# A change to a kernel

A Trainium2 kernel in Tile for eight cores. Each change is traced through the code before it is run; then its result is given, and at the end why.

## The inputs

From the reference program:

~~~python
D_MODEL = 1024
BATCH = 1
SEQ = 512
DEPTH = 1
MEM_LEN = 256
N_BRANCH = 3
MIX_W = D_MODEL // 2
CONV_K = 3
SB_HEADS = 8
SB_HEAD_DIM = MIX_W // SB_HEADS
SB_BLOCK = 128
RET_HEADS = 4
RET_HEAD_DIM = MIX_W // RET_HEADS
RET_CHUNK = 128
XA_HEADS = 4
XA_HEAD_DIM = D_MODEL // XA_HEADS
D_FF = 4 * D_MODEL
ROPE_BASE = 10000.0
EPS = 1e-6
SPLIT_POINTS = tuple(MIX_W * i for i in range(1, 11))
IN_COLS = 10 * MIX_W + N_BRANCH * D_MODEL
kernel_name = "hybrid_gated_conv_stickbreak_retention_block"
_drawn_inputs = setup_float32
def setup_float32(seed: int = 0) -> dict:
    key = jax.random.key(0)
    ks = jax.random.split(key, 20)
    f32 = jnp.float32
    def nrm(k, shape, scale):
        return jax.random.normal(k, shape, f32) * scale
    return {
        "x": nrm(ks[0], (BATCH, SEQ, D_MODEL), 1.0),
        "mem": nrm(ks[1], (BATCH, MEM_LEN, D_MODEL), 1.0),
        "norm_mix_g": 1.0 + nrm(ks[2], (DEPTH, D_MODEL), 0.02),
        "w_in": nrm(ks[3], (DEPTH, D_MODEL, IN_COLS), D_MODEL ** -0.5),
        "b_gate": nrm(ks[4], (DEPTH, N_BRANCH, D_MODEL), 0.02),
        "conv_w": nrm(ks[5], (DEPTH, CONV_K, MIX_W), CONV_K ** -0.5),
        "conv_b": nrm(ks[6], (DEPTH, MIX_W), 0.02),
        "ret_norm_g": 1.0 + nrm(ks[7], (DEPTH, MIX_W), 0.02),
        "w_branch": nrm(ks[8], (DEPTH, N_BRANCH, MIX_W, D_MODEL), MIX_W ** -0.5),
        "w_o": nrm(ks[9], (DEPTH, D_MODEL, D_MODEL), D_MODEL ** -0.5),
        "norm_xa_g": 1.0 + nrm(ks[10], (DEPTH, D_MODEL), 0.02),
        "norm_mem_g": 1.0 + nrm(ks[11], (DEPTH, D_MODEL), 0.02),
        "w_xq": nrm(ks[12], (DEPTH, D_MODEL, D_MODEL), D_MODEL ** -0.5),
        "w_xkv": nrm(ks[13], (DEPTH, D_MODEL, 2 * D_MODEL), D_MODEL ** -0.5),
        "w_xo": nrm(ks[14], (DEPTH, D_MODEL, D_MODEL), D_MODEL ** -0.5),
        "norm_mlp_g": 1.0 + nrm(ks[15], (DEPTH, D_MODEL), 0.02),
        "w_up": nrm(ks[16], (DEPTH, D_MODEL, D_FF), D_MODEL ** -0.5),
        "w_down": nrm(ks[17], (DEPTH, D_FF, D_MODEL), D_FF ** -0.5),
        "final_g": 1.0 + nrm(ks[18], (D_MODEL,), 0.02),
    }
def setup_float32(seed=0):
    import zlib
    import numpy as np
    out = dict(_drawn_inputs(seed))
    spreads = {}
    factors = {'b_gate': 8.0,
     'conv_b': 5.815,
     'ret_norm_g': 8.0,
     'norm_xa_g': 8.0,
     'norm_mem_g': 8.0,
     'norm_mlp_g': 9.959,
     'final_g': 8.51}
    for name, (base, spread) in spreads.items():
        noise = np.random.default_rng([zlib.crc32(name.encode()), seed]).standard_normal(out[name].shape)
        drawn = base * np.exp(spread * noise) if base else spread * noise
        out[name] = __import__('jax').numpy.asarray(drawn.astype(out[name].dtype))
    for name, factor in factors.items():
        out[name] = (out[name] * factor).astype(out[name].dtype)
    return out
def setup_inputs():
    return {k: jnp.asarray(v).astype(jnp.bfloat16) for k, v in setup_float32(0).items()}
~~~

## The kernel

This version passes the check below.

~~~python
import math
import numpy as np
import ml_dtypes
import concourse.bass as bass
from concourse import mybir
BF = mybir.dt.bfloat16
FH = mybir.dt.float16
F32 = mybir.dt.float32
AF = mybir.ActivationFunctionType
ALU = mybir.AluOpType
AX = mybir.AxisListType
G8 = [list(range(8))]
EPS = 1e-6
bf16 = ml_dtypes.bfloat16
def input_shard_spec():
    c = ("core_a", "core_b", "hbm")
    return {"w_up": (None, None, c), "w_down": (None, c, None), "w_xkv": (None, None, c)}
def _consts():
    pos = np.arange(512, dtype=np.float64)
    inv = 10000.0 ** (-np.arange(0, 128, 2, dtype=np.float64) / 128)
    ang = pos[:, None] * inv[None, :]
    cos = np.concatenate([np.cos(ang).T, np.cos(ang).T], 0)
    sin = np.concatenate([np.sin(ang).T, np.sin(ang).T], 0)
    sc = np.zeros((8, 128, 5))
    for c in range(8):
        h, p = c // 2, c % 2
        lg = math.log1p(-(2.0 ** (-5.0 - h)))
        sc[c] = np.array([lg, 128 * p * lg, -128 * p * lg, -128 * p, 128 * p])
    return np.concatenate([cos, sin], 1).astype(np.float16), sc.astype(np.float32)
def kernel(tc, ins, outs):
    nc = tc.nc
    out = outs[0]
    mm = nc.tensor.matmul
    pid = nc.sync.partition_id()
    hd = nc.sync.snap(pid // 2)
    gpid = nc.gpsimd.partition_id()
    ghd = nc.gpsimd.snap(gpid // 2)
    gpar = nc.gpsimd.snap(gpid % 2)
    tpid = nc.tensor.partition_id()
    tpar = nc.tensor.snap(tpid % 2)
    tisv = nc.tensor.snap(tpid // 4)
    vpid = nc.vector.partition_id()
    vpar = nc.vector.snap(vpid % 2)
    def qblk(par, b):
        return bass.ds(par * 128, 128) if b == 0 else bass.ds(par * -128 + 384, 128)
    nc.scalar.preload_act_table_set("natural_log_exp_and_others")
    tabs_np, sc_np = _consts()
    tdram = nc.inline_tensor(tabs_np, name="rtab")
    sdram = nc.inline_tensor(sc_np, name="stab")
    sbuf = tc.sbuf_pool(name="sb", bufs=1)
    psum = tc.psum_pool(name="ps", bufs=7)
    psumj = tc.psum_pool(name="psj", bufs=1)
    wkp = tc.sbuf_pool(name="wk", bufs=2)
    with sbuf as sb, psum as pp, psumj as ppj, wkp as wk:
        def PS(dt=F32, shape=None):
            if dt == F32:
                return pp.tile(shape or [128, 512], F32, tag="ps", name="ps")
            return pp.tile(shape or [128, 1024], dt, tag="ps", name="psb")
        share = dict(wb01="w16a", wxo="w16a", wo="w16b", wmlp="w16b", ya0="wrg", ya1="zz",  mt="mxt", h3a0="xt0", h3a1="xt1", rd0="wg",
                     ball0="wrq", ball1="wrk", tm0="sp0", tm1="a0", tm2="sig")
        share.update(pd0="hT0", pd1="hT1", x2s="cv", x20="og", rd2="wcch", sq30="tab", sq31="dec", sq32="u", t30="vrt", pd2="wsqk", ya2="wsvcb", xg3="wkv", osq="qk", cch="kT", sig="sp0", x21="rsd")
        def T(name, shape, dt=FH):
            return sb.tile(shape, dt, name=name, tag=share.get(name, name))
        dma = nc.sync.dma_start
        E3 = {mybir.EngineType.PE, mybir.EngineType.Activation, mybir.EngineType.DVE, mybir.EngineType.SP}
        def load(tile_, src, n=1):
            k, d = src.shape[1], src.shape[2]
            for c in range(k):
                for e in range(n):
                    w = d // n
                    dma(out=tile_[:, c, e * w:e * w + w], in_=src[:, c, e * w:e * w + w])
        xts = [T(f"xt{q}", [128, 2, 1024], BF) for q in range(2)]
        xr = ins["x"][0].rearrange("(i p) d -> p i d", p=128)
        ct = T("ct", [128, 960], BF)
        vrg = T("vrg", [8, 128], BF)
        for i in range(4):
            dma(out=xts[i // 2][:, i % 2, :], in_=xr[:, i, :])
        nc.scalar.dma_start(out=vrg[:], in_=ins["norm_mix_g"].rearrange("o (k p) -> (o k) p", p=128))
        csc = T("csc", [128, 5], F32)
        nc.scalar.dma_start(out=csc[:], in_=sdram[bass.ds(nc.scalar.partition_id(), 1), :, :].rearrange("o p f -> (o p) f"))
        o = 0
        cdict = {}
        for nme, w in [("ident", 128), ("rot", 128), ("sel", 64), ("negl", 128), ("neg1", 128), ("one", 128), ("strict", 128), ("negbig", 128)]:
            cdict[nme] = ct[:, o:o + w]
            o += w
        ident, rot, sel, negl, neg1, one, strict, negbig = [cdict[k] for k in ("ident", "rot", "sel", "negl", "neg1", "one", "strict", "negbig")]
        nc.vector.memset(ct[:, 0:320], 0.0)
        def sel_(dst, base, cm, step, op, fill):
            nc.gpsimd.affine_select(out=dst, in_=dst, pattern=[[step, dst.shape[1]]], compare_op=op, fill=fill, base=base, channel_multiplier=cm)
        sel_(ident, 0, 1, -1, ALU.not_equal, 1.0)
        vrow = T("vrow", [48, 128], BF)
        nc.gpsimd.memset(vrow[:], 0.0)
        vd = nc.gpsimd.dma_start
        for n, nm in enumerate(["norm_mem_g", "norm_xa_g", "norm_mlp_g"]):
            vd(out=vrow[8 * n + 8:8 * n + 16, :], in_=ins[nm].rearrange("o (k p) -> (o k) p", p=128))
        vd(out=vrow[32:40, :], in_=ins["final_g"].rearrange("(k p) -> k p", p=128))
        vd(out=vrow[40:43, :], in_=ins["b_gate"][0].rearrange("n (t p) -> (n t) p", p=128)[bass.ds(gpid * 3, 3), :])
        vd(out=vrow[43:44, :], in_=ins["ret_norm_g"].rearrange("o (h p) -> (o h) p", p=128)[bass.ds(ghd, 1), :])
        vd(out=vrow[44:47, 64:128], in_=ins["conv_w"][0][:, bass.ds(gpid * 64, 64)])
        vd(out=vrow[47:48, 64:128], in_=ins["conv_b"][:, bass.ds(gpid * 64, 64)])
        wr = ins["w_in"][0].rearrange("(k p) f -> p k f", p=128)
        wg = T("wg", [128, 8, 384], BF)
        wrq = T("wrq", [128, 8, 128], BF)
        wrk = T("wrk", [128, 8, 128], BF)
        wrg = T("wrg", [128, 8, 128], BF)
        wrv = T("wrv", [128, 8, 128], BF)
        wsqk = T("wsqk", [128, 8, 128], BF)
        wcch = T("wcch", [128, 8, 128], BF)
        wsvcb = T("wsvcb", [128, 8, 128], BF)
        tab = T("tab", [128, 2, 512])
        dec = T("dec", [128, 768])
        dma(out=wsqk[:, :, 0:64], in_=wr[:, :, bass.ds(pid * 64 + 512 * 3, 64)])
        dma(out=wsqk[:, :, 64:128], in_=wr[:, :, bass.ds(pid * 64 + 512 * 4, 64)])
        dma(out=wsvcb[:, :, 0:64], in_=wr[:, :, bass.ds(pid * 64 + 512 * 5, 64)])
        dma(out=wsvcb[:, :, 64:128], in_=wr[:, :, bass.ds(pid * 64, 64)])
        dma(out=wrv[:], in_=wr[:, :, bass.ds(hd * 128 + 512 * 8, 128)])
        dma(out=wrq[:], in_=wr[:, :, bass.ds(hd * 128 + 512 * 6, 128)])
        dma(out=wrk[:], in_=wr[:, :, bass.ds(hd * 128 + 512 * 7, 128)])
        dma(out=tab[:].rearrange("p a b -> p (a b)"), in_=tdram[:, :])
        dma(out=wg[:], in_=wr[:, :, bass.ds(pid * 384 + 5120, 384)])
        dma(out=wrg[:], in_=wr[:, :, bass.ds(hd * 128 + 512 * 9, 128)])
        dma(out=wcch[:, :, 0:64], in_=wr[:, :, bass.ds(pid * 64 + 512, 64)])
        dma(out=wcch[:, :, 64:128], in_=wr[:, :, bass.ds(pid * 64 + 1024, 64)])
        mt = T("mt", [128, 2, 1024], BF)
        dma(out=mt[:], in_=ins["mem"][0].rearrange("(i p) d -> p i d", p=128))
        zz = T("zz", [128, 2, 8, 256])
        wkv = T("wkv", [128, 8, 256], BF)
        kvr = ins["w_xkv"][0].rearrange("(k p) f -> p k f", p=128)
        for k in range(4):
            dma(out=wkv[:, 2 * k:2 * k + 2], in_=kvr[:, 2 * k:2 * k + 2])
        mT = zz[:, 1]
        wb01 = T("wb01", [128, 8, 1024], BF)
        wbr = ins["w_branch"][0]
        for q in range(2):
            for c in range(4):
                dma(out=wb01[64 * q:64 * q + 64, 2 * c:2 * c + 2], in_=wbr[1 - q].rearrange("(r p) d -> p r d", p=64)[:, 2 * c:2 * c + 2])
        wb2 = T("wb2", [128, 4, 1024], BF)
        load(wb2[:], wbr[2].rearrange("(r p) d -> p r d", p=128), 2)
        xo = T("xo", [64, 1024], BF)
        dma(out=xo[:], in_=ins["x"][0][bass.ds(pid * 64, 64), :])
        wo = T("wo", [128, 8, 1024], BF)
        wxq = T("wxq", [128, 8, 1024], BF)
        wxr = ins["w_xq"][0].rearrange("(k p) d -> p k d", p=128)
        wor = ins["w_o"][0].rearrange("(k p) d -> p k d", p=128)
        load(wo[:], wor, 2)
        junk = T("junk", [128, 512], BF)
        nc.vector.memset(junk[:], 0.0)
        nc.vector.memset(ct[:, 320:576], -1.0)
        nc.vector.memset(ct[:, 576:832], 1.0)
        nc.vector.memset(ct[:, 832:960], 0.0)
        sel_(sel, -64, 1, -1, ALU.not_equal, 1.0)
        sel_(strict, 0, -1, 1, ALU.is_gt, 0.0)
        sel_(negl, 0, 1, -1, ALU.is_ge, 0.0)
        sel_(rot[:, 0:64], -64, 1, -1, ALU.not_equal, -1.0)
        sel_(rot[:, 64:128], 0, 1, -1, ALU.not_equal, 1.0)
        sel_(negbig, 0, -1, 1, ALU.is_gt, -1e30)
        reld = [wk.tile([128, 128 * nj], FH, name=f"sm{b}", bufs=1) for b, nj in ((0, 2), (1, 4))]
        for b, nj in ((0, 2), (1, 4)):
            nc.gpsimd.iota(reld[b][:], pattern=[[-128, nj], [1, 128]], base=384 * b, channel_multiplier=-1, allow_small_or_imprecise_dtypes=True)
        gfb, gfc = T("gfb", [128, 256], BF), T("gfc", [64, 256], BF)
        for jq in range(4):
            for t_, n in ((gfb, 32), (gfc, 16)):
                vd(out=t_[n * jq:n * jq + n, :], in_=ins["final_g"][256 * jq:256 * jq + 256].unsqueeze(0).to_broadcast([n, 256]))
        jps = ppj.tile([128, 512], F32, name="jps")
        def warm(n):
            for _ in range(n):
                mm(jps[:], lhsT=junk[:, 0:128], rhs=junk[:], start=True, stop=True)
        idh = T("idh", [128, 128])
        nc.vector.tensor_copy(idh[:], ident)
        qsc = T("qsc", [128, 1], F32)
        nc.vector.memset(qsc[0:64, :], 0.125)
        nc.vector.memset(qsc[64:128, :], 1.0)
        epst = T("epst", [128, 1], F32)
        nc.vector.memset(epst[:], EPS)
        def st_sq(src, i, ss, rs):
            jk = wk.tile([128, 512], BF, name="sqj")
            jk2 = wk.tile([128, 512], BF, name="sqj2", bufs=1)
            nc.scalar.activation(jk[:], src[:, 0:512], AF.Square, accum_out=ss[:, i:i + 1])
            nc.vector.scalar_tensor_tensor(jk2[:], src[:, 512:1024], 1.0, src[:, 512:1024], ALU.mult, ALU.mult, accum_out=rs[:, i:i + 1])
        def st_add(i, ss, rs):
            nc.vector.tensor_tensor(rs[:, i:i + 1], rs[:, i:i + 1], ss[:, i:i + 1], ALU.add)
        def st_rs(i, ss, rs):
            nc.scalar.activation(rs[:, i:i + 1], rs[:, i:i + 1], AF.Ln, scale=1.0 / 1024, bias=epst[:])
            nc.scalar.activation(rs[:, i:i + 1], rs[:, i:i + 1], AF.Exp, scale=-0.5)
        def st_dg(i, rs, dg):
            nc.vector.tensor_scalar(dg[:], ident, rs[:, i:i + 1], None, ALU.mult)
        def evac(dst, src, g, k, e=None):
            if (k if e is None else e) % 2 == 0:
                nc.scalar.activation(dst, src, AF.Copy, scale=g[:, k:k + 1])
            else:
                nc.vector.tensor_scalar(dst, src, g[:, k:k + 1], None, ALU.mult)
        hTs = [T(f"hT{q}", [128, 4, 512]) for q in range(2)]
        hT = [hTs[k // 4][:, k % 4, :] for k in range(8)]
        xs = [xts[i // 2][:, i % 2, :] for i in range(4)]
        xss, xrs = T("xss", [128, 4], F32), T("xrs", [128, 4], F32)
        xdg = [T(f"xdg{i}", [128, 128]) for i in range(4)]
        def proj_k(ps, w, k):
            mm(ps, lhsT=w[:, k, :], rhs=hT[k], start=k == 0, stop=k == 7)
        def proj(w, m=128, ps=None):
            ps = PS()[0:m, :] if ps is None else ps
            for k in range(8):
                proj_k(ps, w, k)
            return ps
        def sig1(src, bias, N=512):
            y = wk.tile([128, N], F32, name="ge", bufs=3)
            if bias is None:
                nc.scalar.activation(y[:], src, AF.Exp, scale=-1.0)
            else:
                nc.scalar.activation(y[:], src, AF.Exp, scale=-1.0, bias=bias)
            nc.vector.tensor_scalar(y[:], y[:], 1e13, None, ALU.min)
            return y
        def sig2(dst, y):
            nc.scalar.activation(y[:], y[:], AF.Ln, bias=1.0)
            nc.scalar.activation(dst, y[:], AF.Exp, scale=-1.0)
        s64 = lambda ap: ap.rearrange("p (s r) -> p s r", s=8)
        vsb = T("vsb", [128, 4, 64])
        vrt = T("vrt", [128, 4, 128])
        vmean = T("vmean", [128, 4], F32)
        mss, mrs = T("mss", [128, 2], F32), T("mrs", [128, 2], F32)
        mdg = [T(f"mdg{i}", [128, 128]) for i in range(2)]
        br = T("br0", [128, 8, 64])
        brr = T("br1", [128, 8, 64])
        nc.gpsimd.memset(brr[:], 0.0)
        gs = [T(f"gs{t}", [128, 8, 64]) for t in range(3)]
        u = T("u", [128, 514])
        nc.vector.memset(u[64:128, 0:2], 0.0)
        W = [512 - 128 * i for i in range(4)]
        with tc.manual_schedule(engines=E3):
            warm(9)
            gp_ = PS(BF)
            nc.tensor.transpose(gp_[:, 0:8], vrg[:], ident[0:8, 0:8])
            g_mix = T("gmix", [128, 8], F32)
            tps = [PS() for _ in range(6)]
            def xmm(tp, i, k):
                mm(tp[:, 128 * i:128 * i + 128], lhsT=xs[i][:, 128 * k:128 * k + 128], rhs=xdg[i][:], start=True, stop=True)
            st = (xss, xrs)
            st_sq(xs[0], 0, *st)
            st_add(0, *st)
            st_sq(xs[1], 1, *st)
            st_rs(0, *st)
            st_add(1, *st)
            st_sq(xs[2], 2, *st)
            st_dg(0, xrs, xdg[0])
            st_rs(1, *st)
            st_add(2, *st)
            nc.vector.tensor_copy(g_mix[:], gp_[:, 0:8])
            for k in range(6):
                xmm(tps[k], 0, k)
            st_sq(xs[3], 3, *st)
            st_dg(1, xrs, xdg[1])
            st_rs(2, *st)
            st_add(3, *st)
            for k in range(6):
                xmm(tps[k], 1, k)
            st_dg(2, xrs, xdg[2])
            st_rs(3, *st)
            st_dg(3, xrs, xdg[3])
            for k in range(6):
                xmm(tps[k], 2, k)
            for k in range(6):
                xmm(tps[k], 3, k)
                evac(hT[k], tps[k][:], g_mix, k)
            for k in range(6, 8):
                tp = PS()
                for i in range(4):
                    xmm(tp, i, k)
                evac(hT[k], tp[:], g_mix, k)
            qkp, svp = PS(), PS()
            for k in range(4):
                proj_k(qkp[:], wsqk, k)
            for k in range(4, 8):
                proj_k(svp[:], wsvcb, k - 4)
                proj_k(qkp[:], wsqk, k)
            qk = T("qk", [128, 512])
            nc.scalar.activation(qk[:], qkp[:], AF.Copy, scale=qsc[:])
            dece = []
            for b in range(2):
                e_ = wk.tile([128, 512], F32, name="ge", bufs=3)
                nc.scalar.activation(e_[:, 0:256 + 256 * b], reld[b][:], AF.Exp, scale=csc[:, 0:1], bias=csc[:, 1 + b:2 + b])
                dece.append(e_)
            def decm(b):
                n = 256 + 256 * b
                nc.vector.scalar_tensor_tensor(dec[:, 256 * b:256 * b + n], reld[b][:], csc[:, 3 + b:4 + b], dece[b][:, 0:n], ALU.is_ge, ALU.mult)
            for k in range(4, 8):
                proj_k(svp[:], wsvcb, k)
            kps = PS()
            mm(kps[0:64, :], lhsT=sel, rhs=qk[:], start=True, stop=True)
            kT = T("kT", [64, 512])
            nc.vector.tensor_copy(kT[:], kps[0:64, :])
            decm(0)
            svcb = T("svcb", [128, 512])
            nc.scalar.activation(svcb[:], svp[:], AF.Copy)
            vp = PS().rearrange("p (i e) -> p i e", i=4)
            def vproj(i):
                for k in range(8):
                    mm(vp[:, i, :], lhsT=hT[k][:, 128 * i:128 * i + 128], rhs=wrv[:, k, :], start=k == 0, stop=k == 7)
            vproj(0)
            zt = [PS() for _ in range(3)]
            zps = [zt[0][:, 0:512], zt[1][:, 0:384], zt[2][:, 0:256], zt[1][:, 384:512]]
            sps, spt = [None] * 4, [None] * 4
            for i in reversed(range(4)):
                mm(zps[i], lhsT=kT[:, 128 * i:128 * i + 128], rhs=qk[0:64, 128 * i:512], start=i != 1, stop=False, skip_group_check=True)
            def sp1(i):
                t_ = wk.tile([128, 512], F32, name="sbt")
                nc.vector.tensor_scalar(t_[:, 0:W[i]], zps[i], 30.0, None, ALU.min)
                spt[i] = t_
            def sp2(i):
                t_ = spt[i]
                nc.scalar.activation(t_[:, 0:W[i]], t_[:, 0:W[i]], AF.Exp)
                nc.scalar.activation(t_[:, 0:W[i]], t_[:, 0:W[i]], AF.Ln, bias=1.0)
            def sp3(i):
                s_ = T(f"sp{i}", [128, W[i]])
                nc.vector.tensor_tensor(s_[:], zps[i], spt[i][:, 0:W[i]], ALU.max)
                nc.vector.tensor_tensor(s_[:, 0:128], s_[:, 0:128], strict, ALU.mult)
                sps[i] = s_
            def qproj(w):
                ps = PS()[:, 0:256]
                for k in range(8):
                    for b in range(2):
                        mm(ps[:, 128 * b:128 * b + 128], lhsT=w[:, k, :], rhs=hTs[k // 4][:, k % 4, qblk(tpar, b)], start=k == 0 and b == 0, stop=k == 7, skip_group_check=True)
                return ps
            def ropeA(p_, n, N):
                b_ = wk.tile([128, N], FH, name=f"rb{n}", bufs=1)
                nc.scalar.activation(b_[:], p_, AF.Copy, scale=1.0 if n == 0 else 128 ** -0.5)
                t2 = wk.tile([128, N], FH, name=f"rt2{n}", bufs=1)
                if n == 0:
                    for b in range(2):
                        nc.gpsimd.tensor_tensor(t2[:, 128 * b:128 * b + 128], b_[:, 128 * b:128 * b + 128], tab[:, 0, qblk(gpar, b)], ALU.mult)
                else:
                    nc.gpsimd.tensor_tensor(t2[:], b_[:], tab[:, 0, :], ALU.mult)
                return b_, t2
            def ropeB(b_, N):
                rp = PS()[:, 0:N]
                mm(rp, lhsT=rot, rhs=b_[:], start=True, stop=True)
                return rp
            def ropeC(rp, t2, n, N):
                t1 = wk.tile([128, N], FH, name=f"rt1{n}", bufs=1)
                if n == 0:
                    for b in range(2):
                        nc.vector.tensor_tensor(t1[:, 128 * b:128 * b + 128], rp[:, 128 * b:128 * b + 128], tab[:, 1, qblk(vpar, b)], ALU.mult)
                else:
                    nc.vector.tensor_tensor(t1[:], rp, tab[:, 1, :], ALU.mult)
                q_ = T(f"qr{n}", [128, N])
                nc.vector.tensor_tensor(q_[:], t1[:], t2[:], ALU.add)
                return q_
            def acc(i):
                z = zps[i]
                mm(z[:, 0:128], lhsT=ident, rhs=negbig, start=False, stop=False, skip_group_check=True)
                for j in reversed(range(i + 1, 4)):
                    mm(z[:, 128 * (j - i):W[i]], lhsT=neg1, rhs=sps[j][:], start=False, stop=False, skip_group_check=True)
                mm(z, lhsT=negl, rhs=sps[i][:], start=False, stop=True, skip_group_check=True)
            a_s = [T(f"a{i}", [128, W[i]]) for i in range(4)]
            def aexp(i):
                nc.scalar.activation(a_s[i][:], zps[i], AF.Exp)
            def gate_k(ps, t, k0, k1):
                for k in range(k0, k1):
                    mm(ps[:], lhsT=wg[:, k, 128 * t:128 * t + 128], rhs=hT[k], start=k == 0, stop=k == 7)
            def gate(t):
                ps = PS()
                for k in range(8):
                    mm(ps[:], lhsT=wg[:, k, 128 * t:128 * t + 128], rhs=hT[k], start=k == 0, stop=k == 7)
                return ps
            sp1(3)
            sp1(2)
            sp2(3)
            vproj(1)
            sp3(3)
            sp1(1)
            sp2(2)
            vproj(2)
            vproj(3)
            svt = PS()
            for i in range(4):
                mm(svt[:, 64 * i:64 * i + 64], lhsT=svcb[0:64, 128 * i:128 * i + 128], rhs=idh[0:64, 0:64], start=i == 0, stop=True, skip_group_check=True)
            mm(svt[:, 256:304], lhsT=vrow[:], rhs=ident[0:48, 0:48], start=False, stop=True, skip_group_check=True)
            sp3(2)
            sp1(0)
            sp2(1)
            sp3(1)
            sp2(0)
            nc.vector.reduce_sum(vmean[:], vp, axis=AX.X)
            nc.vector.scalar_tensor_tensor(vrt[:], vmean[:].unsqueeze(2).to_broadcast([128, 4, 128]), -1.0 / 128, vp, ALU.mult, ALU.add)
            nc.vector.tensor_copy(vsb[:].rearrange("p i e -> p (i e)"), svt[:, 0:256])
            rqp = qproj(wrq)
            vec = T("vec", [128, 48], F32)
            nc.vector.tensor_copy(vec[:], svt[:, 256:304])
            nb = T("nb", [128, 3], F32)
            nc.vector.tensor_scalar(nb[:], vec[:, 40:43], -1.0, None, ALU.mult)
            g_mem, g_xa, g_mlp, g_fin = [vec[:, 8 * n:8 * n + 8] for n in range(1, 5)]
            bq_, tq_ = ropeA(rqp, 0, 256)
            sp3(0)
            rkp = PS()
            for k in range(4):
                proj_k(rkp[:], wrk, k)
            rpq = ropeB(bq_, 256)
            for k in range(4, 8):
                proj_k(rkp[:], wrk, k)
            qr0 = ropeC(rpq, tq_, 0, 256)
            decm(1)
            acc(3)
            acc(2)
            bk_, tk_ = ropeA(rkp[:], 1, 512)
            nc.gpsimd.tensor_copy(zz[:, 0], wkv[:])
            aexp(3)
            aexp(2)
            acc(1)
            aexp(1)
            acc(0)
            rpk = ropeB(bk_, 512)
            aexp(0)
            qr1 = ropeC(rpk, tk_, 1, 512)
            def st_sqA(i):
                jk = wk.tile([128, 512], BF, name="sqj")
                nc.scalar.activation(jk[:], mt[:, i, 0:512], AF.Square, accum_out=mss[:, i:i + 1])
            def st_sqB(i):
                jk2 = wk.tile([128, 512], BF, name="sqj2", bufs=1)
                nc.vector.scalar_tensor_tensor(jk2[:], mt[:, i, 512:1024], 1.0, mt[:, i, 512:1024], ALU.mult, ALU.mult, accum_out=mrs[:, i:i + 1])
            g0 = PS()
            gate_k(g0, 0, 0, 6)
            st_sqA(0)
            st_sqA(1)
            st_sqB(0)
            sms = []
            for b, nj, c0 in ((0, 2, 0), (1, 4, 256)):
                s_ = PS()[:, 0:128 * nj]
                for j in range(nj):
                    mm(s_[:, 128 * j:128 * j + 128], lhsT=qr1[:, 128 * j:128 * j + 128], rhs=qr0[:, 128 * b:128 * b + 128], start=True, stop=True)
                sm = wk.tile([128, 128 * nj], FH, name=f"sm{b}", bufs=1)
                nc.vector.tensor_tensor(sm[:], s_, dec[:, c0:c0 + 128 * nj], ALU.mult)
                sms.append(sm)
            st_sqB(1)
            for i in range(2):
                st_add(i, mss, mrs)
            osb = PS()
            for i, a_ in enumerate(a_s):
                mm(osb[0:64, 128 * i:512], lhsT=vsb[:, i, :], rhs=a_[:], start=i == 0, stop=i == 3, skip_group_check=True)
            gate_k(g0, 0, 6, 8)
            y0 = sig1(g0[:], nb[:, 0:1])
            for i in range(2):
                st_rs(i, mss, mrs)
            rgp = qproj(wrg)
            yg = sig1(rgp, None, 256)
            oret = PS()[:, 0:256]
            for b, nj in ((0, 2), (1, 4)):
                for j in range(nj):
                    mm(oret[:, 128 * b:128 * b + 128], lhsT=vrt[:, j, :], rhs=sms[b][:, 128 * j:128 * j + 128], start=j == 0, stop=j == nj - 1)
            osq = T("osq", [128, 256], BF)
            nc.scalar.activation(osq[:], oret, AF.Square)
            sig2(gs[0][:].rearrange('p s r -> p (s r)'), y0)
            nc.vector.tensor_copy(br[0:64, :, :], s64(osb[0:64, :]))
            sig = T("sig", [128, 256])
            sig2(sig[:], yg)
            sg = T("sg", [128, 256])
            nc.vector.scalar_tensor_tensor(sg[:], rgp, vec[:, 43:44], sig[:], ALU.mult, ALU.mult)
            for i in range(2):
                st_dg(i, mrs, mdg[i])
            hi = slice(64, 128)
            ccp = PS()
            for k in range(5):
                proj_k(ccp[:], wcch, k)
            varp = PS()[:, 0:256]
            mm(varp, lhsT=one, rhs=osq[:], start=True, stop=True)
            for k in range(5, 8):
                proj_k(ccp[:], wcch, k)
            rsd = T("rsd", [128, 256], F32)
            nc.scalar.activation(rsd[:], varp, AF.Ln, scale=1.0 / 128, bias=epst[:])
            nc.scalar.activation(rsd[:], rsd[:], AF.Exp, scale=-0.5)
            cch = T("cch", [128, 512])
            nc.scalar.activation(cch[:], ccp, AF.Copy)
            og = T("og", [128, 256], F32)
            nc.vector.tensor_tensor(og[:], oret, sg[:], ALU.mult)
            g1 = PS()
            gate_k(g1, 1, 0, 8)
            chp = PS()
            mm(chp[64:128, :], lhsT=ident[:, 0:64], rhs=cch[:], start=True, stop=True)
            for b in range(2):
                ds_ = bass.ds(vpar * 2, 2) if b == 0 else bass.ds(vpar * -2 + 6, 2)
                bb = lambda ap: ap[:, 128 * b:128 * b + 128].rearrange("p (s r) -> p s r", s=2)
                nc.vector.tensor_tensor(brr[:, ds_, :], bb(og), bb(rsd), ALU.mult)
            ball = [T(f"ball{q}", [128, 8, 64]) for q in range(2)]
            def branch_exchange(q, b_):
                with tc.collective(replica_groups=G8, shared_outs=[ball[q][:]], sems=1, stream=f"b{q}") as cc:
                    n = cc.remote_dma_broadcast_einops(ball[q][:], b_[:], remote_sem=cc.sems[0], rearrange="R p S f -> S p R f")
                    cc.wait_inc(cc.sems[0], n, acquire=[ball[q][:]])
            branch_exchange(1, brr)
            nc.vector.tensor_tensor(u[hi, 2:514], chp[hi, :], cch[hi, :], ALU.mult)
            y1 = sig1(g1[:], nb[:, 1:2])
            cv = T("cv", [128, 512], F32)
            nc.vector.tensor_scalar(cv[hi, :], u[hi, 0:512], vec[hi, 44:45], vec[hi, 47:48], ALU.mult, ALU.add)
            nc.vector.scalar_tensor_tensor(cv[hi, :], u[hi, 1:513], vec[hi, 45:46], cv[hi, :], ALU.mult, ALU.add)
            nc.vector.scalar_tensor_tensor(cv[hi, :], u[hi, 2:514], vec[hi, 46:47], cv[hi, :], ALU.mult, ALU.add)
            mtp = []
            def mtr(k2):
                tp = PS().rearrange("p (k m) -> p k m", k=2)
                for kk in range(2):
                    k = 2 * k2 + kk
                    for i in range(2):
                        mm(tp[:, kk, 128 * i:128 * i + 128], lhsT=mt[:, i, 128 * k:128 * k + 128], rhs=mdg[i][:], start=True, stop=True)
                mtp.append(tp)
            def mev(k2):
                for k in (2 * k2, 2 * k2 + 1):
                    evac(mT[:, k, :], mtp[k2][:, k % 2, :], g_mem, k, k2 // 2)
            mtr(0)
            mtr(1)
            mev(0)
            sig2(gs[1][:].rearrange('p s r -> p (s r)'), y1)
            g2 = PS()
            gate_k(g2, 2, 0, 8)
            mtr(2)
            mtr(3)
            nc.vector.tensor_tensor(br[hi, :, :], s64(svcb[hi, :]), s64(cv[hi, :]), ALU.mult)
            y2_ = sig1(g2[:], nb[:, 2:3])
            bret = T("bret", [128, 4, 64])
            b2v = ball[1][:].rearrange("p (h e) r -> p h e r", e=2)
            nc.vector.tensor_tensor(bret[:], b2v[:, :, 0, :], b2v[:, :, 1, :], ALU.add)
            mev(1)
            sig2(gs[2][:].rearrange('p s r -> p (s r)'), y2_)
            mev(2)
            mev(3)
            gall = T("gall", [128, 8, 3, 64])
            with tc.collective(replica_groups=G8, shared_outs=[gall[:]], sems=3, stream="a") as cc:
                for t in range(3):
                    n = cc.remote_dma_broadcast_einops(gall[:, :, t, :], gs[t][:], remote_sem=cc.sems[t], rearrange="R p S f -> S p R f")
                for t in range(3):
                    cc.wait_inc(cc.sems[t], n, acquire=[gall[:]])
            ga = gall[:].rearrange("p r t f -> p (r t) f")
            branch_exchange(0, br)
        LN64 = math.log(64.0)
        bq = T("bq", [128, 1], F32)
        nc.vector.memset(bq[:], LN64 - math.log(16.0))
        b2 = T("b2", [128, 1], F32)
        nc.vector.memset(b2[:], LN64)
        gs64 = T("gs64", [128, 16], F32)
        nc.vector.tensor_scalar(gs64[:, 0:8], g_xa, 1.0 / 64, None, ALU.mult)
        nc.vector.tensor_scalar(gs64[:, 8:16], g_mlp, 1.0 / 64, None, ALU.mult)
        wxo = T("wxo", [128, 8, 1024], BF)
        wmlp = T("wmlp", [128, 8192], BF)
        wup = wmlp[:, 0:4096].rearrange("p (k d) -> p k d", k=8)
        wdn = wmlp[:, 4096:8192].rearrange("p (k d) -> p k d", k=4)
        H4 = [slice(0, 4), slice(4, 8)]
        def P4():
            return PS()[:, 0:256].rearrange("p (j r) -> p j r", j=4)
        def half(name, dt=FH, n=2):
            return [T(f"{name}{q}", [128, 4, 64], dt) for q in range(n)]
        def lin(w, src, order):
            ps = [P4(), P4()]
            for a in range(2):
                for j in range(8):
                    for n, k in enumerate(order[4 * a:4 * a + 4]):
                        mm(ps[j // 4][:, j % 4, :], lhsT=w[:, k, 128 * j:128 * j + 128], rhs=src[k], start=a == 0 and n == 0 and j % 4 == 0, stop=a == 1 and n == 3, skip_group_check=True)
            return ps
        with tc.manual_schedule(engines={mybir.EngineType.PE, mybir.EngineType.SP}):
            xoT = T("xoT", [128, 8, 64], BF)
            xp = PS(BF)
            for k in range(8):
                nc.tensor.transpose(xp[:, 64 * k:64 * k + 64], xo[:, 128 * k:128 * k + 128], ident[0:64, 0:64])
            nc.vector.tensor_copy(xoT[:].rearrange("p k r -> p (k r)"), xp[:, 0:512])
            kvp_ = PS()
            zf = zz[:].rearrange("p a k f -> p (a k f)")
            def kvproj(k):
                for i in range(2):
                    mm(kvp_[:, 256 * i:256 * i + 256], lhsT=zf[:, bass.ds(tisv * 2048 + 256 * k + 128 * i, 128)], rhs=zf[:, bass.ds(tisv * -2048 + 2048 + 256 * k, 256)], start=k == 0 and i == 0, stop=k == 7, skip_group_check=True)
            for k in range(4):
                kvproj(k)
            up = [None, None, [P4(), P4()]]
            for j in range(8):
                jc = slice(128 * j, 128 * j + 128)
                for h in range(4):
                    mm(up[2][j // 4][:, j % 4, :], lhsT=wb2[:, h, jc], rhs=bret[:, h, :], start=h == 0, stop=h == 3)
            for k in range(4, 7):
                kvproj(k)
            up[0], up[1] = [P4(), P4()], [P4(), P4()]
            for j in range(8):
                jc = slice(128 * j, 128 * j + 128)
                for r in range(8):
                    mm(up[0][j // 4][:, j % 4, :], lhsT=wb01[64:128, r, jc], rhs=ball[0][64:128, r, :], start=r == 0, stop=r == 7)
                    mm(up[1][j // 4][:, j % 4, :], lhsT=wb01[0:64, r, jc], rhs=ball[0][0:64, r, :], start=r == 0, stop=r == 7)
            kvproj(7)
            hold = T("hold", [1, 3, 64])
            dma(out=hold[:, 0, :], in_=gs[1][127:128, 7, :])
            load(wxq[:], wxr, 2)
            load(wxo[:], ins["w_xo"][0].rearrange("(k p) d -> p k d", p=128), 2)
            kvm = T("kvm", [128, 512])
            kv = T("kv", [128, 8, 2, 256])
            nc.scalar.activation(kvm[:], kvp_[:], AF.Copy)
            with tc.collective(replica_groups=G8, shared_outs=[kv[:]], sems=1, stream="c") as cc:
                n = cc.remote_dma_broadcast_einops(kv[:].rearrange("p r i f -> p r (i f)"), kvm[:], remote_sem=cc.sems[0], repeat="R p f -> S p R f")
                cc.wait_inc(cc.sems[0], n, acquire=[kv[:]])
            mg = half("mg")
            tm = [half(f"tm{n}_") for n in range(3)]
            def merge(n, hf):
                nc.vector.tensor_tensor(tm[n][hf][:], up[n][hf], ga[:, 8 * n + 4 * hf:8 * n + 4 * hf + 4, :], ALU.mult)
            merge(2, 0)
            merge(2, 1)
            for hf in range(2):
                merge(0, hf)
                nc.vector.tensor_tensor(tm[2][hf][:], tm[0][hf][:], tm[2][hf][:], ALU.add)
                merge(1, hf)
                nc.vector.tensor_tensor(mg[hf][:], tm[1][hf][:], tm[2][hf][:], ALU.add)
            y = lin(wo, [mg[k // 4][:, k % 4, :] for k in range(8)], range(8))
            load(wup, ins["w_up"][0].rearrange("(k p) d -> p k d", p=128))
            x1, xg, sq1 = half("x1", F32), half("xg"), half("sq1_", BF)
            for hf in range(2):
                nc.vector.tensor_tensor(x1[hf][:], y[hf], xoT[:, H4[hf], :], ALU.add)
                nc.vector.tensor_tensor(xg[hf][:], x1[hf][:], gs64[:, 4 * hf:4 * hf + 4].unsqueeze(2).to_broadcast([128, 4, 64]), ALU.mult)
                nc.scalar.activation(sq1[hf][:], x1[hf][:], AF.Square)
            warm(3)
            qp = lin(wxq, [xg[k // 4][:, k % 4, :] for k in range(8)], range(8))
            rsp = PS()
            for k in range(8):
                for hh in range(2):
                    mm(rsp[64 * hh:64 * hh + 64, 0:1], lhsT=sq1[k // 4][:, k % 4, :], rhs=one[:, 0:1], start=k == 0, stop=k == 7)
            rs1 = T("rs1", [128, 1], F32)
            nc.scalar.activation(rs1[:], rsp[:, 0:1], AF.Ln, scale=1.0 / 1024, bias=epst[:])
            nc.scalar.activation(rs1[:], rs1[:], AF.Exp, scale=-0.5, bias=bq[:])
            nrs1 = T("nrs1", [128, 1], F32)
            nc.vector.tensor_scalar(nrs1[:], rs1[:], -1.0, None, ALU.mult)
            qx = half("qx")
            nc.scalar.activation(qx[0][:], qp[0], AF.Copy)
            nc.vector.tensor_copy(qx[1][:], qp[1])
            warm(2)
            sc = [PS()[:, 0:256] for _ in range(2)]
            for hl in range(2):
                for dk in range(2):
                    for hh in range(2):
                        mm(sc[hl][64 * hh:64 * hh + 64, :], lhsT=qx[hh][:, 2 * hl + dk, :], rhs=kv[:, 2 * hh + hl, dk, :], start=dk == 0, stop=dk == 1)
            warm(6)
            mx, sm2, pe_, pT, ox = T("mx", [128, 2], F32), T("sm2", [128, 2], F32), [], [], []
            for hl in range(2):
                nc.vector.reduce_max(mx[:, hl:hl + 1], sc[hl], axis=AX.X)
                nc.vector.tensor_tensor(mx[:, hl:hl + 1], mx[:, hl:hl + 1], nrs1[:], ALU.mult)
                p_ = T(f"pe{hl}", [128, 256])
                nc.scalar.activation(p_[:], sc[hl], AF.Exp, scale=rs1[:], bias=mx[:, hl:hl + 1], accum_out=sm2[:, hl:hl + 1])
                nc.vector.reciprocal(sm2[:, hl:hl + 1], sm2[:, hl:hl + 1])
                nc.vector.tensor_scalar(p_[:], p_[:], sm2[:, hl:hl + 1], None, ALU.mult)
                pe_.append(p_)
            for hl in range(2):
                ptp = PS(FH)
                for m in range(2):
                    nc.tensor.transpose(ptp[:, 128 * m:128 * m + 128], pe_[hl][:, 128 * m:128 * m + 128], idh[:])
                t_ = T(f"pT{hl}", [128, 2, 128])
                nc.vector.tensor_copy(t_[:].rearrange("p a b -> p (a b)"), ptp[:, 0:256])
                pT.append(t_)
            for hl in range(2):
                op = P4()
                for hh in range(2):
                    for dk in range(2):
                        j = 4 * hh + 2 * hl + dk
                        for m in range(2):
                            mm(op[:, 2 * hh + dk, :], lhsT=kv[:, 4 + 2 * hh + hl, m, 128 * dk:128 * dk + 128], rhs=pT[hl][:, m, 64 * hh:64 * hh + 64], start=m == 0, stop=m == 1)
                o_ = T(f"ox{hl}", [128, 4, 64])
                nc.scalar.activation(o_[:], op, AF.Copy)
                ox.append(o_)
            warm(2)
            y2 = lin(wxo, [ox[(k // 2) % 2][:, 2 * (k // 4) + k % 2, :] for k in range(8)], [0, 1, 4, 5, 2, 3, 6, 7])
            x2, sq2 = half("x2", F32), half("sq2_", BF)
            xg3 = T("xg3", [128, 2, 8, 32])
            for hf in range(2):
                nc.vector.tensor_tensor(x2[hf][:], y2[hf], x1[hf][:], ALU.add)
                gb = gs64[:, 8 + 4 * hf:12 + 4 * hf].unsqueeze(2).to_broadcast([128, 4, 32])
                for q in range(2):
                    nc.vector.tensor_tensor(xg3[:, q, H4[hf], :], x2[hf][:, :, 32 * q:32 * q + 32], gb, ALU.mult)
                nc.scalar.activation(sq2[hf][:], x2[hf][:], AF.Square)
            x2s = T("x2s", [128, 2, 8, 32], F32)
            for hf in range(2):
                nc.scalar.activation(x2s[:, :, H4[hf], :], x2[hf][:].rearrange("p k (q c) -> p q k c", q=2), AF.Copy, scale=1.0 / 64)
            r2p = PS()
            for k in range(8):
                mm(r2p[:, 0:64], lhsT=one, rhs=sq2[k // 4][:, k % 4, :], start=k == 0, stop=k == 7)
            rs2 = T("rs2", [128, 2, 32], F32)
            nc.scalar.activation(rs2[:].rearrange("p q c -> p (q c)"), r2p[:, 0:64], AF.Ln, scale=1.0 / 1024, bias=epst[:])
            nc.scalar.activation(rs2[:], rs2[:], AF.Exp, scale=-1.0, bias=b2[:])
            h3a = [T(f"h3a{q}", [128, 8, 256]) for q in range(2)]
            with tc.collective(replica_groups=G8, shared_outs=[a_[:] for a_ in h3a], sems=2, stream="d") as cc:
                for q in range(2):
                    n = cc.remote_dma_broadcast_einops(h3a[q][:], xg3[:, q, :, :].rearrange("p k c -> p (k c)"), remote_sem=cc.sems[q], repeat="R p f -> S p R f")
                for q in range(2):
                    cc.wait_inc(cc.sems[q], n, acquire=[h3a[q][:]])
            dma(out=hold[:, 1, 0:32], in_=xg3[127:128, 1, 7, :])
            load(wdn, ins["w_down"][0].rearrange("(k p) d -> p k d", p=128), 2)
            warm(12)
            uu = [T(f"uu{q}", [128, 4, 256], BF) for q in range(2)]
            for q in range(2):
                hv = h3a[q][:].rearrange("p r (k c) -> p k r c", k=8)
                for f2 in range(2):
                    ps = PS()[:].rearrange("p (f n) -> p f n", f=2)
                    for ff in range(2):
                        f = 2 * f2 + ff
                        for k in range(8):
                            mm(ps[:, ff, :], lhsT=wup[:, k, 128 * f:128 * f + 128], rhs=hv[:, k], start=k == 0, stop=k == 7)
                    rl = wk.tile([128, 2, 256], FH, name="rl")
                    nc.scalar.activation(rl[:], ps, AF.Relu)
                    nc.vector.tensor_tensor(uu[q][:, 2 * f2:2 * f2 + 2, :], rl[:], rl[:], ALU.mult)
            pieces = [(0, 0, 32), (1, 0, 16), (1, 16, 16)]
            pd = [T(f"pd{i}", [128, 8, 8, n], BF) for i, (q, c0, n) in enumerate(pieces)]
            rd = [T(f"rd{i}", [128, 8, 8 * n], BF) for i, (q, c0, n) in enumerate(pieces)]
            with tc.collective(replica_groups=G8, shared_outs=[r_[:] for r_ in rd], sems=3, stream="e") as cc:
                incs = []
                for i, (q, c0, n) in enumerate(pieces):
                    for j2 in range(4):
                        ps = PS()[:, 0:16 * n].rearrange("p (j n) -> p j n", j=2)
                        for jj in range(2):
                            j = 2 * j2 + jj
                            for f in range(4):
                                mm(ps[:, jj, :], lhsT=wdn[:, f, 128 * j:128 * j + 128], rhs=uu[q][:, f, :].rearrange("p (r c) -> p r c", c=32)[:, :, c0:c0 + n], start=f == 0, stop=f == 3)
                        dv = pd[i][:, :, 2 * j2:2 * j2 + 2, :]
                        sv = ps.rearrange("p j (s c) -> p s j c", s=8)
                        if j2 % 2 == 0:
                            nc.scalar.activation(dv, sv, AF.Copy)
                        else:
                            nc.vector.tensor_copy(dv, sv)
                    incs.append(cc.remote_dma_broadcast_einops(rd[i][:], pd[i][:].rearrange("p s j c -> p s (j c)"), remote_sem=cc.sems[i], rearrange="R p S f -> S p R f"))
                for i in range(3):
                    cc.wait_inc(cc.sems[i], incs[i], acquire=[rd[i][:]])
            ya = [T(f"ya{i}", [4 * n, 8, 256], BF) for i, (q, c0, n) in enumerate(pieces)]
            yr = [T(f"yr{i}", [4 * n, 256], BF) for i, (q, c0, n) in enumerate(pieces)]
            with tc.collective(replica_groups=G8, shared_outs=[y_[:] for y_ in ya], sems=3, stream="f") as cc:
                incs = []
                for i, (q, c0, n) in enumerate(pieces):
                    if i:
                        warm(6)
                    x3 = T(f"x3{i}", [128, 2, 4, n])
                    t3 = T(f"t3{i}", [128, 8, n], F32)
                    sq3 = T(f"sq3{i}", [128, 8, 4, n], BF)
                    for hf in range(2):
                        sp = PS()[:, 0:4 * n]
                        for r in range(8):
                            mm(sp, lhsT=ident, rhs=rd[i][:, r, 4 * n * hf:4 * n * hf + 4 * n], start=r == 0, stop=r == 7)
                        nc.vector.tensor_tensor(t3[:, H4[hf], :], sp.rearrange("p (j c) -> p j c", j=4), rs2[:, q, c0:c0 + n].unsqueeze(1).to_broadcast([128, 4, n]), ALU.mult)
                        pv = lambda ap: ap.rearrange("p (a l) c -> p a l c", l=2)
                        xv = x3[:, :, 2 * hf:2 * hf + 2, :].rearrange("p l a c -> p a l c")
                        nc.vector.tensor_tensor(xv, pv(t3[:, H4[hf], :]), pv(x2s[:, q, H4[hf], c0:c0 + n]), ALU.add)
                        for a in range(2):
                            nc.scalar.activation(sq3[:, 4 * hf + 2 * a:4 * hf + 2 * a + 2], xv[:, a].unsqueeze(2).to_broadcast([128, 2, 4, n]), AF.Square)
                    tp = PS(FH)
                    for l in range(2):
                        nc.tensor.transpose(tp[0:4 * n, 128 * l:128 * l + 128], x3[:, l].rearrange("p a c -> p (a c)"), idh[:])
                    rp = PS()
                    for k in range(8):
                        mm(rp[0:4 * n, 0:1], lhsT=sq3[:, k].rearrange("p a c -> p (a c)"), rhs=one[:, 0:1], start=k == 0, stop=k == 7)
                    rs3 = T(f"rs3{i}", [4 * n, 1], F32)
                    nc.scalar.activation(rs3[:], rp[0:4 * n, 0:1], AF.Ln, scale=4.0, bias=epst[0:4 * n, :])
                    nc.scalar.activation(rs3[:], rs3[:], AF.Exp, scale=-0.5, bias=b2[0:4 * n, :])
                    nc.vector.scalar_tensor_tensor(yr[i][:], tp[0:4 * n, 0:256], rs3[:], (gfb if n == 32 else gfc)[:], ALU.mult, ALU.mult)
                    incs.append(cc.remote_dma_broadcast_einops(ya[i][:], yr[i][:], remote_sem=cc.sems[i], repeat="R p f -> S p R f"))
                for i in range(3):
                    cc.wait_inc(cc.sems[i], incs[i], acquire=[ya[i][:]])
            for i, (q, c0, n) in enumerate(pieces):
                for jq in range(4):
                    eng = nc.sync if i < 2 or jq % 2 == 0 else nc.scalar
                    r0 = 32 * q + c0
                    eng.dma_start(out=out[0].rearrange("(r p) d -> p r d", p=64)[r0:r0 + n, :, 256 * jq:256 * jq + 256], in_=ya[i][n * jq:n * jq + n, :, :])
~~~

## The check

Each version is built for the chip and then run in the instruction-level simulator with its race detector on. The run must end, and the outputs must be finite and agree with the reference within bounds. A version can fail by a data race, a semaphore race, a deadlock, NaN or inf, wrong values, a read of memory that it has not written, or a refusal by the build. The simulator fills memory that was never written with NaN and refuses most reads of bytes that still belong to an earlier tile. Tile gives a tile its slot at its first write; tiles of one tag take their slots in the order in which the code first writes them, while other ready work may be reordered; a deadlock over slots is found when the kernel is built.

## Change 1, to the kernel above

~~~diff
--- before.py
+++ after.py
@@ -157,10 +157,9 @@
         reld = [wk.tile([128, 128 * nj], FH, name=f"sm{b}", bufs=1) for b, nj in ((0, 2), (1, 4))]
         for b, nj in ((0, 2), (1, 4)):
             nc.gpsimd.iota(reld[b][:], pattern=[[-128, nj], [1, 128]], base=384 * b, channel_multiplier=-1, allow_small_or_imprecise_dtypes=True)
-        gfb, gfc = T("gfb", [128, 256], BF), T("gfc", [64, 256], BF)
-        for jq in range(4):
-            for t_, n in ((gfb, 32), (gfc, 16)):
-                vd(out=t_[n * jq:n * jq + n, :], in_=ins["final_g"][256 * jq:256 * jq + 256].unsqueeze(0).to_broadcast([n, 256]))
+        gfb = T("gfb", [128, 256], BF)
+        for a in range(4):
+            vd(out=gfb[a::4, :], in_=ins["final_g"][256 * a:256 * a + 256].unsqueeze(0).to_broadcast([32, 256]))
         jps = ppj.tile([128, 512], F32, name="jps")
         def warm(n):
             for _ in range(n):
@@ -692,7 +691,7 @@
                     nc.scalar.activation(rl[:], ps, AF.Relu)
                     nc.vector.tensor_tensor(uu[q][:, 2 * f2:2 * f2 + 2, :], rl[:], rl[:], ALU.mult)
             pieces = [(0, 0, 32), (1, 0, 16), (1, 16, 16)]
-            pd = [T(f"pd{i}", [128, 8, 8, n], BF) for i, (q, c0, n) in enumerate(pieces)]
+            pd = [T(f"pd{i}", [128, 8, 2, 4, n], BF) for i, (q, c0, n) in enumerate(pieces)]
             rd = [T(f"rd{i}", [128, 8, 8 * n], BF) for i, (q, c0, n) in enumerate(pieces)]
             with tc.collective(replica_groups=G8, shared_outs=[r_[:] for r_ in rd], sems=3, stream="e") as cc:
                 incs = []
@@ -703,13 +702,13 @@
                             j = 2 * j2 + jj
                             for f in range(4):
                                 mm(ps[:, jj, :], lhsT=wdn[:, f, 128 * j:128 * j + 128], rhs=uu[q][:, f, :].rearrange("p (r c) -> p r c", c=32)[:, :, c0:c0 + n], start=f == 0, stop=f == 3)
-                        dv = pd[i][:, :, 2 * j2:2 * j2 + 2, :]
+                        dv = pd[i][:, :, :, j2, :]
                         sv = ps.rearrange("p j (s c) -> p s j c", s=8)
                         if j2 % 2 == 0:
                             nc.scalar.activation(dv, sv, AF.Copy)
                         else:
                             nc.vector.tensor_copy(dv, sv)
-                    incs.append(cc.remote_dma_broadcast_einops(rd[i][:], pd[i][:].rearrange("p s j c -> p s (j c)"), remote_sem=cc.sems[i], rearrange="R p S f -> S p R f"))
+                    incs.append(cc.remote_dma_broadcast_einops(rd[i][:], pd[i][:].rearrange("p s l a c -> p s (l a c)"), remote_sem=cc.sems[i], rearrange="R p S f -> S p R f"))
                 for i in range(3):
                     cc.wait_inc(cc.sems[i], incs[i], acquire=[rd[i][:]])
             ya = [T(f"ya{i}", [4 * n, 8, 256], BF) for i, (q, c0, n) in enumerate(pieces)]
@@ -717,36 +716,31 @@
             with tc.collective(replica_groups=G8, shared_outs=[y_[:] for y_ in ya], sems=3, stream="f") as cc:
                 incs = []
                 for i, (q, c0, n) in enumerate(pieces):
-                    if i:
-                        warm(6)
-                    x3 = T(f"x3{i}", [128, 2, 4, n])
-                    t3 = T(f"t3{i}", [128, 8, n], F32)
-                    sq3 = T(f"sq3{i}", [128, 8, 4, n], BF)
-                    for hf in range(2):
+                    warm(2)
+                    x3 = T(f"x3{i}", [128, 2, n, 4])
+                    t3 = T(f"t3{i}", [128, 2, 4, n], F32)
+                    sq3 = T(f"sq3{i}", [128, 2, 4, n, 4], BF)
+                    xv = [x3[:, l].rearrange("p c a -> p a c") for l in range(2)]
+                    tp = PS(FH)
+                    for l in range(2):
                         sp = PS()[:, 0:4 * n]
                         for r in range(8):
-                            mm(sp, lhsT=ident, rhs=rd[i][:, r, 4 * n * hf:4 * n * hf + 4 * n], start=r == 0, stop=r == 7)
-                        nc.vector.tensor_tensor(t3[:, H4[hf], :], sp.rearrange("p (j c) -> p j c", j=4), rs2[:, q, c0:c0 + n].unsqueeze(1).to_broadcast([128, 4, n]), ALU.mult)
-                        pv = lambda ap: ap.rearrange("p (a l) c -> p a l c", l=2)
-                        xv = x3[:, :, 2 * hf:2 * hf + 2, :].rearrange("p l a c -> p a l c")
-                        nc.vector.tensor_tensor(xv, pv(t3[:, H4[hf], :]), pv(x2s[:, q, H4[hf], c0:c0 + n]), ALU.add)
-                        for a in range(2):
-                            nc.scalar.activation(sq3[:, 4 * hf + 2 * a:4 * hf + 2 * a + 2], xv[:, a].unsqueeze(2).to_broadcast([128, 2, 4, n]), AF.Square)
-                    tp = PS(FH)
+                            mm(sp, lhsT=ident, rhs=rd[i][:, r, 4 * n * l:4 * n * l + 4 * n], start=r == 0, stop=r == 7)
+                        nc.vector.tensor_tensor(t3[:, l], sp.rearrange("p (j c) -> p j c", j=4), rs2[:, q, c0:c0 + n].unsqueeze(1).to_broadcast([128, 4, n]), ALU.mult)
+                        nc.vector.tensor_tensor(xv[l], t3[:, l], x2s[:, q, l::2, c0:c0 + n], ALU.add)
+                        nc.scalar.activation(sq3[:, l], xv[l].unsqueeze(3).to_broadcast([128, 4, n, 4]), AF.Square)
                     for l in range(2):
-                        nc.tensor.transpose(tp[0:4 * n, 128 * l:128 * l + 128], x3[:, l].rearrange("p a c -> p (a c)"), idh[:])
+                        nc.tensor.transpose(tp[0:4 * n, 128 * l:128 * l + 128], x3[:, l].rearrange("p c a -> p (c a)"), idh[:])
                     rp = PS()
                     for k in range(8):
-                        mm(rp[0:4 * n, 0:1], lhsT=sq3[:, k].rearrange("p a c -> p (a c)"), rhs=one[:, 0:1], start=k == 0, stop=k == 7)
+                        mm(rp[0:4 * n, 0:1], lhsT=sq3[:, k // 4, k % 4].rearrange("p c a -> p (c a)"), rhs=one[:, 0:1], start=k == 0, stop=k == 7)
                     rs3 = T(f"rs3{i}", [4 * n, 1], F32)
                     nc.scalar.activation(rs3[:], rp[0:4 * n, 0:1], AF.Ln, scale=4.0, bias=epst[0:4 * n, :])
                     nc.scalar.activation(rs3[:], rs3[:], AF.Exp, scale=-0.5, bias=b2[0:4 * n, :])
-                    nc.vector.scalar_tensor_tensor(yr[i][:], tp[0:4 * n, 0:256], rs3[:], (gfb if n == 32 else gfc)[:], ALU.mult, ALU.mult)
+                    nc.vector.scalar_tensor_tensor(yr[i][:], tp[0:4 * n, 0:256], rs3[:], gfb[0:4 * n, :], ALU.mult, ALU.mult)
                     incs.append(cc.remote_dma_broadcast_einops(ya[i][:], yr[i][:], remote_sem=cc.sems[i], repeat="R p f -> S p R f"))
                 for i in range(3):
                     cc.wait_inc(cc.sems[i], incs[i], acquire=[ya[i][:]])
             for i, (q, c0, n) in enumerate(pieces):
-                for jq in range(4):
-                    eng = nc.sync if i < 2 or jq % 2 == 0 else nc.scalar
-                    r0 = 32 * q + c0
-                    eng.dma_start(out=out[0].rearrange("(r p) d -> p r d", p=64)[r0:r0 + n, :, 256 * jq:256 * jq + 256], in_=ya[i][n * jq:n * jq + n, :, :])
+                r0 = 32 * q + c0
+                dma(out=out[0].rearrange("(r p) (a d) -> (p a) r d", p=64, a=4)[4 * r0:4 * r0 + 4 * n], in_=ya[i][:])
~~~

### Trace

1. Hunks in diff order.
 - Constants: `gfb` and `gfc` become one `gfb` [128, 256], filled by four DMAs into `gfb[a::4, :]` instead of eight into contiguous partition blocks.
 - `pd[i]` goes from [128, 8, 8, n] to [128, 8, 2, 4, n]. Tags hT0, hT1 and wsqk stay.
 - The evacuation target becomes `pd[i][:, :, :, j2, :]`, and the send view becomes `"p s l a c -> p s (l a c)"`.
 - Piece loop: `warm(2)` runs always. `x3`, `t3` and `sq3` are reshaped, the loop runs over l instead of hf, `tp` is created earlier, and row order is (c a) instead of (a c).
 - `yr` reads `gfb[0:4 * n, :]`.
 - Output: one `dma` per piece instead of four.

2. Does the stepped fill cover every partition that is read? For a=0 the partitions are 0, 4, ..., 124. For a=3 they are 3, 7, ..., 127. Each trip names 32 partitions, matching the source `to_broadcast([32, 256])`. The four sets are disjoint and cover 0..127, so the readers `gfb[0:128]` and `gfb[0:64]` meet no unwritten byte. Partition 4c+a holds `final_g[256a:256a+256]`.

3. Is a partition step of 4 legal? The Trainium skill, in the SBUF page, requires a one-row step in dim 0 of compute engine operands. This operand belongs to a DMA on the gpsimd queue. The DMA page warns about non-leading dims that step partitions, because the partition comes from dim 0 alone. Here the step is in dim 0, and the later dim is 256 contiguous elements inside the row. The compute reader takes `gfb[0:4 * n, :]`, which steps by one row. The DMA operand is outside both prohibitions. The skill does not show a stepped dim 0 explicitly, so a small residue remains on the builder's side.

4. Name removal. `gfc` occurred at its creation, in the fill loop and in the `yr` line; all three are gone. `gfb` keeps its own tag and is loaded once. `H4` is still defined for its other users.

5. `pd` writes. For j2=0, `dv` is [128, 8, 2, n] at a=0; `sv = ps.rearrange("p j (s c) -> p s j c", s=8)` is [128, 8, 2, n] with j=jj. So j = 2*j2 + jj lands at l=jj, a=j2. Middle trip j2=2: j=4 goes to (0,2) and j=5 to (1,2). Last trip j2=3: j=6 goes to (0,3) and j=7 to (1,3). All eight (l, a) cells are written before the send. Per partition, n=32 needs 8*2*4*32*2 = 4096 bytes, equal to the earlier 8*8*32*2, so the tags do not grow. The operand has three free dims, as before.

6. The send. `(l a c)` is contiguous, since the strides are 4n, n and 1. It yields [128, 8, 8n], the same shape as `rd[i]` expects. The einops string, semaphores `cc.sems[i]`, increments and waits are unchanged. `rd[i][:, r, 4n*l + n*a + c]` is therefore feature block j = 2a+l, row c, from rank r.

7. The sum over ranks. For l=0, `rd[i][:, r, 0:4n]` covers j=0,2,4,6; for l=1, `4n:8n` covers j=1,3,5,7. `sp` is 4n columns, at most 128, in one bank, with start on r=0 and stop on r=7. The residual operand is `x2s[:, q, l::2, c0:c0 + n]`: j=l, l+2, l+4, l+6, giving [128, 4, n] with a in the same order. With l=1 the last index is 7 of 8, in range. For i=2, q=1, c0=16, n=16, so the columns are 16..31 of 32. Right values meet.

8. Shapes at the vector instructions. `t3[:, l]` is [128, 4, n] fp32, `sp.rearrange("p (j c) -> p j c", j=4)` is [128, 4, n], and `rs2` is broadcast to [128, 4, n]. That instruction has one PSUM input, within the limit of one. The add has two SBUF inputs, both from partition 0, so they share a quadrant. Its output `xv[l]` has a-step 1 and c-step 4 within a row, legal in fp16 SBUF. `t30` is 2*4*32*4 = 1024 bytes, equal to `vrt`.

9. Does the squared copy replicate correctly? `xv[l].unsqueeze(3).to_broadcast([128, 4, n, 4])` gives value(a, c) repeated over four, and is written to `sq3[:, l]` of shape [4, n, 4]. Then `sq3[:, k // 4, k % 4]` flattened as `(c a)` puts the square of block j = 2(k%4) + k//4, row c, at column 4c+a'. For k=0, 5 and 7 the blocks are 0, 3 and 7; k=0..7 visits all eight once. So `rp[4c+a', 0]` is the full sum over 1024 features for row c. Columns: 4n = 128 or 64. `sq30` takes 2*4*32*4*2 = 2048 bytes, equal to `tab`; `sq31` and `sq32` take 1024, within `dec` (1536) and `u` (1028).

10. The transpose. `x3[:, l].rearrange("p c a -> p (c a)")` is contiguous, so output row 4c+a, column 128l+p is feature 256a + 128l + p. The `gfb` row 4c+a at that column is `final_g[256a + 128l + p]`. Dtypes stay fp16 in and fp16 PSUM out. Both transposes follow both l trips, so `x3` is fully written. Disjoint columns of `tp` are overwritten and nothing accumulates there.

11. Could the early `tp = PS(FH)` upset the seven slots of tag "ps"? The slot comes at first write. The first writes run sp(l=0), sp(l=1), tp, rp, the order of the earlier version. PE program order is fixed by `manual_schedule` and writes in that same order. Each sp is freed after its vector multiply, which needs only `rd` and `rs2`; `tp` is held until the `yr` line, which needs `rs3` and so the later tile `rp`, but a piece uses only four tiles of the seven slots (two sp, `tp`, `rp`), so no cycle forms.

12. `warm(2)` at i=0 adds two matmuls into `jps`, in its own pool with its own bank. `junk` was memset and has an unshared tag. Each uses start=True, is never read, and its only neighbours on that bank are other PE writes from the same row tile. No dependency is added on the collective.

13. The output. `"(r p) (a d) -> (p a) r d"` with p=64, a=4 has p stride 1024 and a stride 256; 4*256 = 1024, so the merged dim is a single stride of 256 with count 256. The slice for i=0 is 0:128, for i=1 it is 128:192, for i=2 it is 192:256. The shape [4n, 8, 256] equals `ya[i][:]`. Partition 4c+a, rank r lands at row 64r+32q+c0+c, column 256a. The three pieces cover all rows, disjointly.

14. Can the output DMA start early? `cc.wait_inc(cc.sems[i], incs[i], acquire=[ya[i][:]])` is unchanged, and the DMA reads the whole acquired tile. The DMA uses 128 or 64 leading partitions with 512-byte destination runs: 8 per partition, at most 1024 in all, far under the 65,535 descriptors per engine. The removed `nc.scalar` DMAs carried no explicit waits with them.

15. Weighing. No race, unwritten byte, layout mismatch or space growth was found. The riskiest new access is the stepped write `gfb[a::4, :]`, with the split-and-merge view of `out` next. The first closes on dim 0 being the stepped dim and on full coverage by a=0..3; the second closes on 4*256 = 1024. The remaining doubt is builder support for stepped slices. The forecast is a pass.

Verdict before the run: it passes the check (chance of passing: 90 in 100).

### Result

The version passed the check.

## Why change 1 passed

A near version read memory that it had not written, or went out of bounds:

~~~text
concourse.bass_interp.WorkerFailure: Worker process crashed during simulation: 1 (exit code 1), 2 (exit code 1), 3 (exit code 1), 4 (exit code 1), 5 (exit code 1), 6 (exit code 1), 7 (exit code 1), 8 (exit code 1)
Worker 1 raised ValueError: gfb_233: access pattern [[1024, 32], [1, 1024]] at element offset 0, with 2-byte elements, spans bytes [0, 2048) of each partition, counted from the tensor's first byte there, but the tensor's bytes there are [0, 512). On trn2 a run past the end does not wrap into the next partition: it lands on whatever is allocated after the tensor in the same one. Keep the access inside the tensor, or allocate one tensor that covers the whole range
[cut]
~~~

From that version to this one:

~~~diff
--- before.py
+++ after.py
@@ -159,5 +159,6 @@
             nc.gpsimd.iota(reld[b][:], pattern=[[-128, nj], [1, 128]], base=384 * b, channel_multiplier=-1, allow_small_or_imprecise_dtypes=True)
         gfb = T("gfb", [128, 256], BF)
-        vd(out=gfb[:].rearrange("(c a) d -> c a d", a=4), in_=ins["final_g"].rearrange("(a d) -> a d", a=4).unsqueeze(0).to_broadcast([32, 4, 256]))
+        for a in range(4):
+            vd(out=gfb[a::4, :], in_=ins["final_g"][256 * a:256 * a + 256].unsqueeze(0).to_broadcast([32, 256]))
         jps = ppj.tile([128, 512], F32, name="jps")
         def warm(n):
~~~

The new row order 4c+a needs `final_g` block a on every fourth partition of `gfb`, and that write is where the change could most easily have broken. The near version wrote it with one DMA into `gfb[:].rearrange("(c a) d -> c a d", a=4)`. Its middle dim steps a whole partition row, and the message shows what it became: `[[1024, 32], [1, 1024]]`. Dim 0 steps four rows of 256, and a and d have merged into a run of 1024 elements, 2048 bytes, where the tensor has 512 bytes per partition. Such a run does not wrap into the next partition, as both the message and the DMA page state.

In this version `vd(out=gfb[a::4, :], ...)` keeps the partition step in dim 0 and leaves 256 contiguous elements, 512 bytes, inside the row. The four trips a=0..3 name 32 partitions each and cover all 128, so partition 4c+a holds `final_g[256a:256a+256]`.

The consumers agree with that order: `x3` transposes as `(c a)`, the `l::2` residual matches the `(l a c)` send layout, and `"(r p) (a d) -> (p a) r d"` merges p and a in DRAM, where 4*256 = 1024.

The trace in hindsight. The forecast was right. Steps 2 and 3 decided it: full coverage by a=0..3, and the partition step kept in dim 0. Step 9 holds on recount: "`sq31` and `sq32` take 1024, within `dec` (1536) and `u` (1028)". `sq3` is [128, 2, 4, n, 4] in BF, so n=16 gives 2*4*16*4*2 = 1024 bytes, and 2*4*32*4*2 = 2048 for n=32, equal to `tab` [128, 2, 512] in FH. The other sums (4096 for `pd0`, 1024 for `t30`) hold too. The result settles for the checker the doubt left open in step 3, that a stepped dim 0 is accepted on a DMA into SBUF. On a chip this is not run.

To carry over. When a change interleaves rows across SBUF partitions, check that each DMA's SBUF side steps partitions in dim 0 only, with later dims staying inside the tensor's row, and that the separate DMAs together cover every partition read.
